# A change to a kernel

A Trainium2 kernel in Tile. Each change is traced through the code before it is run; then its result is given, and at the end why.

## The inputs

From the reference program:

~~~python
D_MODEL = 1024
BATCH = 1
SEQ = 256
DEPTH = 2
GRID_W = 64
CTX_LEN = 256
EPS = 1e-6
NEG_INF = -1e30
W_A = 256
W_B = 256
W_C = 256
W_D = 256
D_MIX = W_A + W_B + W_C + W_D
N_GROUPS = 4
GROUP_W = D_MIX // N_GROUPS
CONV_A = 3
CONV_B = 31
CHUNK = 128
H_C = 4
DH_C = W_C // H_C
H_D = 4
DH_D = W_D // H_D
WIN_R = 8
WIN_C = 16
OFF_A = 0
OFF_B = OFF_A + 3 * W_A
OFF_C = OFF_B + 2 * W_B
OFF_D = OFF_C + 2 * W_C
OFF_KV = OFF_D + W_D
IN_COLS = OFF_D + 3 * W_D
D_FF = 2816
N_EXPERTS = 8
TOP_K = 2
D_FF_EXPERT = 3584
MOE_BLOCK = 128
N_DENSE = (DEPTH + 1) // 2
N_MOE = DEPTH // 2
kernel_name = "hybrid_headgroup_dit_moe"
_drawn_inputs = setup_inputs
def setup_inputs(seed: int = 0) -> dict:
    key = jax.random.key(seed)
    ks = jax.random.split(key, 32)
    L = DEPTH
    def nrm(k, shape, scale):
        return jax.random.normal(k, shape, jnp.float32) * scale
    return {
        "x": nrm(ks[0], (BATCH, SEQ, D_MODEL), 1.0),
        "c": nrm(ks[1], (BATCH, D_MODEL), 1.0),
        "ctx": nrm(ks[2], (BATCH, CTX_LEN, D_MODEL), 1.0),
        "c_ctx": nrm(ks[3], (D_MODEL,), 1.0),
        "w_mod": nrm(ks[4], (L, D_MODEL, 6 * D_MODEL), 0.5 * D_MODEL ** -0.5),
        "b_mod": nrm(ks[5], (L, 6 * D_MODEL), 0.01),
        "norm1_g": 1.0 + nrm(ks[6], (L, D_MODEL), 0.1),
        "norm2_g": 1.0 + nrm(ks[7], (L, D_MODEL), 0.1),
        "w_in": nrm(ks[8], (L, D_MODEL, IN_COLS), D_MODEL ** -0.5),
        "conv_a_w": nrm(ks[9], (L, CONV_A, W_A), CONV_A ** -0.5),
        "conv_b_w": nrm(ks[10], (L, CONV_B, W_B), CONV_B ** -0.5),
        "conv_b_b": nrm(ks[11], (L, W_B), 0.02),
        "conv_ln_g": 1.0 + nrm(ks[12], (L, W_B), 0.1),
        "conv_ln_b": nrm(ks[13], (L, W_B), 0.1),
        "sgu_ln_g": 1.0 + nrm(ks[14], (L, W_C), 0.1),
        "sgu_ln_b": nrm(ks[15], (L, W_C), 0.1),
        "sgu_w": nrm(ks[16], (L, H_C, CHUNK, CHUNK), CHUNK ** -0.5),
        "sgu_b": 1.0 + nrm(ks[17], (L, H_C, CHUNK), 0.1),
        "rpb": nrm(ks[18], (L, H_D, 2 * WIN_R - 1, 2 * WIN_C - 1), 0.1),
        "group_g": 1.0 + nrm(ks[19], (L, D_MIX), 0.1),
        "w_out": nrm(ks[20], (L, D_MIX, D_MODEL), D_MIX ** -0.5),
        "ffn_w1": nrm(ks[21], (N_DENSE, D_MODEL, D_FF), D_MODEL ** -0.5),
        "ffn_w3": nrm(ks[22], (N_DENSE, D_MODEL, D_FF), D_MODEL ** -0.5),
        "ffn_w2": nrm(ks[23], (N_DENSE, D_FF, D_MODEL), D_FF ** -0.5),
        "router_w": nrm(ks[24], (N_MOE, D_MODEL, N_EXPERTS), D_MODEL ** -0.5),
        "router_b": nrm(ks[25], (N_MOE, N_EXPERTS), 0.01),
        "moe_w1": nrm(ks[26], (N_MOE, N_EXPERTS, D_MODEL, D_FF_EXPERT), D_MODEL ** -0.5),
        "moe_w3": nrm(ks[27], (N_MOE, N_EXPERTS, D_MODEL, D_FF_EXPERT), D_MODEL ** -0.5),
        "moe_w2": nrm(ks[28], (N_MOE, N_EXPERTS, D_FF_EXPERT, D_MODEL), D_FF_EXPERT ** -0.5),
        "final_g": 1.0 + nrm(ks[29], (D_MODEL,), 0.1),
    }
def setup_inputs(seed=0):
    import zlib
    import numpy as np
    out = dict(_drawn_inputs(seed))
    spreads = {}
    factors = {'conv_b_b': 5.878,
     'sgu_ln_g': 3.414,
     'sgu_ln_b': 3.205,
     'sgu_b': 3.734,
     'rpb': 8.0,
     'router_b': 6.232}
    for name, (base, spread) in spreads.items():
        noise = np.random.default_rng([zlib.crc32(name.encode()), seed]).standard_normal(out[name].shape)
        drawn = base * np.exp(spread * noise) if base else spread * noise
        out[name] = __import__('jax').numpy.asarray(drawn.astype(out[name].dtype))
    for name, factor in factors.items():
        out[name] = (out[name] * factor).astype(out[name].dtype)
    return out
~~~

## The kernel

This version passes the check below. Parts that the changes do not touch are left out, as marked.

~~~python
from contextlib import ExitStack
import concourse.bass as bass
import concourse.tile as tile
from concourse import mybir
from concourse.bass import ds
from concourse._compat import with_exitstack
F32 = mybir.dt.float32
F32R = mybir.dt.float32r
I32 = mybir.dt.int32
AF = mybir.ActivationFunctionType
OP = mybir.AluOpType
AX = mybir.AxisListType
P = 128
D = 1024
KD = 8
NFF = 22
NE = 8
NSL = 7
# ... lines 19 to 28 left out
def tile_hybrid_headgroup_dit_moe(ctx: ExitStack, tc: tile.TileContext, a, out: bass.AP):
    nc = tc.nc
    cp = ctx.enter_context(tc.tile_pool(name="cp", bufs=1))
    pp = ctx.enter_context(tc.tile_pool(name="pp", bufs=1, space=bass.MemoryType.PSUM))
# ... lines 33 to 39 stand in the diff
    oT = oM2 + M2N
    oR = oT + NTMP * 512
    def fa(o, *shape):
# ... lines 43 to 49 left out
            v = v.rearrange("p (a b c) -> p a b c", a=shape[0], b=shape[1])
        return v
    def ra(o, *shape):
# ... lines 53 to 59 stand in the diff
    xs = fa(0, 4, D)
    G = [fa(4096 + i * D, D) for i in range(4)]
    tmp_n = [0]
    def tmp(*shape):
        i = tmp_n[0] % NTMP
        tmp_n[0] += 1
        return fa(oT + i * 512, *shape)
# ... lines 67 to 76 stand in the diff
    chunks = []
    raw_of = {}
    raw_j = []
    def w_dma(n=None):
        while free_slots and st["dma"] < (len(plan) if n is None else n):
            j = st["dma"]
            o = free_slots.pop(0)
            raw_of[j] = o
            src = plan[j][1]
            nc.sync.dma_start(o, src() if callable(src) else src)
# ... lines 87 to 96 stand in the diff
            free_slots.remove(o)
    def w_split(n):
        while st["split"] < min(n, len(chunks) if LIM[0] is None else LIM[0]):
            i = st["split"]
            j, c = chunks[i]
            while raw_j and raw_j[0] < j and len(plan[raw_j[0]]) == 3:
                r = raw_j.pop(0)
                plan[r][2](raw_of[r].rearrange("p (a b) -> p a b", a=2))
                release(r)
            if j >= st["dma"]:
                w_dma()
            if j >= st["dma"]:
# ... lines 109 to 130 stand in the diff
    GRP = {"bg": 0, "cg": 1, "xa": 2, "ba": 3, "bgate": 4, "cu": 5, "cv": 6, "q": 7, "k": 8, "v": 9}
    def p_win(l, g):
        plan.append((("win", l, g), a["w_in"][l, GRP[g]]))
    def p_mod(l, n):
        for r in range(2):
            plan.append((("mod", l, n), a["w_mod"][l, n, r]))
    def p_modr(l, b):
        plan.append((("modr", l, b), a["w_modt"][l, b], lambda raw: mod_rows(l, b, raw)))
    def p_wout(l, order):
        for j in order:
            plan.append((("wout", l, j), a["w_out"][l, j]))
    ident = cp.tile([P, P], F32, name="ident")
    tri = cp.tile([P, P], F32, name="tri")
    ones = cp.tile([P, P], F32, name="ones")
    iota = cp.tile([P, 256], F32, name="iota")
    sel_ = cp.tile([P, 256], F32, name="sel")
    pv = cp.tile([P, 2, NPV], F32, name="pv")
    lc = cp.tile([P, 1280], F32, name="lc")
    cc = cp.tile([P, 8, 2], F32, name="cc")
    cs32 = cp.tile([P, 8, 32], F32, name="cs32")
    rw = cp.tile([P, 8, NE], F32, name="rw")
    rb = cp.tile([P, NE], F32, name="rb")
    modT = [cp.tile([P, 48, 2], F32, name=f"modT{l}") for l in range(2)]
    small = cp.tile([P, 272], F32, name="small")
    ti = cp.tile([P, 16], I32, name="ti")
# ... lines 156 to 168 left out
    def load_lc(l, eng):
        eng.dma_start(sgu_g, a["sgu_ln_g"][l:l + 1].to_broadcast([P, 256]))
        eng.dma_start(sgu_b, a["sgu_ln_b"][l:l + 1].to_broadcast([P, 256]))
        for h in range(4):
            eng.dma_start(sgu_bias[(h % 2) * 64:(h % 2) * 64 + 64, h // 2, :],
                                a["sgu_b"][l, h:h + 1].to_broadcast([64, P]))
        eng.dma_start(sgu_w, a["sgu_w"][l])
    bgs = []
    def pump(n=1):
        for _ in range(n):
            for g in list(bgs):
# ... lines 180 to 183 left out
    def drain(g):
        for _ in g:
# ... lines 186 to 205 left out
        for _ in range(n):
            nc.tensor.matmul(b[:, 0:P], ones, ones, start=True, stop=True)
    def mod_slice(l, n, want, each=None):
        kind, half = divmod(n, 2)
        ps = bank("acc" if n < 4 else "mm")
        for r in range(2):
# ... lines 212 to 215 left out
            raw = raw_of[j].rearrange("p (a b) -> p a b", a=4)
            for q in range(4):
                nc.tensor.matmul(ps[32 * q:32 * q + 32], cs32[:, 4 * r + q, :], raw[:, q], start=r == 0, stop=r == 1,
                                 skip_group_check=True)
# ... lines 220 to 243 left out
        for hf in range(2):
# ... lines 245 to 265 left out
    def g_row(l, blk, slot, s=LAT, late=False):
        bs = [bank(), bank()]
# ... lines 268 to 270 left out
        for hf in range(2):
# ... lines 272 to 277 left out
    class H:
        def __init__(self, h, l):
            self.h, self.l = h, l
        def cols(self, o, n):
            return H(self.h[:, :, o:o + n], self.l[:, :, o:o + n])
    def row_norm(tbs, xn_o):
        ss = sm(len(tbs))
# ... lines 285 to 293 left out
        for _ in norm_steps(*args):
# ... lines 295 to 310 left out
    def t_block(key, h, n, tag="mm"):
        ps = bank(tag)[:, 0:n]
        wh, wl = w_next(key)
# ... lines 314 to 316 left out
    class T_pair:
# ... lines 318 to 320 left out
        def go(self, b, *ks):
# ... lines 322 to 324 left out
            wh, wl = self.ws[b]
            for k in ks:
                mm3(self.ps[b], wh[:, k * P:k * P + P], wl[:, k * P:k * P + P], h.h[:, k], h.l[:, k], k == 0, k == KD - 1)
    def v_group(key, hs, tag="acc"):
        accs = [bank(tag)[:, 0:256] for _ in hs]
        for c in range(2):
            wh, wl = w_next(key)
# ... lines 332 to 337 left out
    class Mix:
# ... lines 339 to 344 left out
        def part(self, o, n=256):
# ... lines 346 to 348 left out
        def two(self, o, s):
# ... lines 350 to 384 left out
        def conv(self, acc, pad, name, b, nk, bias, k0=0, k1=None):
# ... lines 386 to 395 left out
        def ln_rows(self, src, dst):
            n = len(src)
            mv = sm(2 * n)
            for i in range(n):
                bs = sm(6)
# ... lines 401 to 493 left out
        def gen_d(self, streams, tag="acc"):
            items = [(s, p, qb) for p in range(2) for qb in range(2) for s in range(len(streams))]
# ... lines 496 to 530 left out
            def pv_(it):
# ... lines 532 to 537 left out
                for j in range(n):
                    v = kvs[j // 2][1]
                    for hh in range(2):
                        h = 2 * p_ + hh
                        nc.tensor.matmul(bk[hh * 64:hh * 64 + 64, qb * P:qb * P + P], v[:, j % 2, h * 64:h * 64 + 64],
                                         pts[it, hh][:, j * P:j * P + P], start=j == 0, stop=j == n - 1,
                                         skip_group_check=True)
# ... lines 545 to 574 left out
    def w_out(l, order, yn, mid=None):
        accs = [bank("acc") for _ in range(4)]
        n = 0
        for j in order[:3]:
            for c in range(2):
                k = 2 * j + c
                wh, wl = w_next(("wout", l, j))
# ... lines 582 to 590 left out
    def residual(accs, s, g, sq):
        ss = sm(4)
# ... lines 593 to 613 left out
    def hid(s, f):
# ... lines 615 to 617 left out
    HS = 8192
    def ffn13(h, first):
# ... lines 620 to 625 left out
        for f in range(NFF):
            if f == 0:
                ws = [w_next(("ffn13", f), b) for b in range(2)]
                ps = [bank() for _ in range(2)]
                for q in (LAT, CTX):
# ... lines 631 to 633 left out
                    for (wh, wl), p in zip(ws, ps):
                        for k in range(KD):
                            mm3(p[:, q * 256:q * 256 + 256], wh[:, k * P:k * P + P], wl[:, k * P:k * P + P],
                                hq.h[:, k], hq.l[:, k], k == 0, k == KD - 1)
                fin(*ps, f)
            else:
                p1, p3 = [t_block(("ffn13", f), h, 512) for _ in range(2)]
                fin(p1, p3, f)
    def ffn2(s):
        accs = []
        hs = {}
        def prep(f):
            if f >= NFF:
                return
            o = HS + (f % 3) * 512
            hh, hl = ra(o, 256), ra(o + 256, 256)
            nc.scalar.copy(hh, hid(s, f))
            nc.vector.tensor_sub(hl, hid(s, f), hh)
            hs[f] = (hh, hl)
# ... lines 653 to 655 left out
        accs += [bank("acc") for _ in range(4)]
        for f in range(NFF - 2):
            prep(f + 2)
            wh, wl = w_next(("ffn2", f // 2))
            hh, hl = hs.pop(f)
            for t in range(2):
                for hf in range(2):
                    mm3(accs[2 * t + hf], hh[:, t * P:t * P + P], hl[:, t * P:t * P + P],
                        wh[:, hf * 512:hf * 512 + 512], wl[:, hf * 512:hf * 512 + 512], f == 0, False)
            yield
        last_tile(("ffn2", NFF // 2 - 1), accs, [hs.pop(NFF - 2), hs.pop(NFF - 1)])
# ... lines 667 to 675 left out
    for i, g in enumerate(WIN0):
# ... lines 677 to 680 left out
    for _ in range(2):
# ... lines 682 to 684 left out
    for f in range(NFF):
        plan.append((("ffn13", f), a["ffn13"][f]))
# ... lines 687 to 692 left out
    for ps in range(2):
        for j in range(NFF // 2):
# ... lines 695 to 697 left out
            plan.append((("ffn2", j), a["ffn_w2"][j]))
    for g in ("cg", "xa", "k", "v", "bg"):
        p_win(1, g)
# ... lines 701 to 706 stand in the diff
        if p == 0:
            return a[w][0, i, r]
        o = (i * 2 + r) * P
        return lambda: a[w].rearrange("e i r p c -> e (i r p) c")[ds(expert_of[p](), 1), o:o + P].rearrange("e p c -> p (e c)")
    def p_moe(w, g):
        for r in range(2):
            plan.append(((w, *divmod(g, NSL)), moe_tile(w, *divmod(g, NSL), r)))
    for g in range(LAST + 2):
        if g <= LAST:
            ws = [("moe_w1", g), ("moe_w3", g), ("moe_w2", g - 1)]
            if g in (NSL, (NE - 1) * NSL):
                ws = ws[2:] + ws[:2]
            for w, h in ws:
                if h >= 0:
                    p_moe(w, h)
# ... lines 722 to 735 stand in the diff
    man = ctx.enter_context(ExitStack())
    man.enter_context(tc.manual_schedule())
    nc.sync.dma_start(cc, a["cc"])
    nc.sync.dma_start(xs[:, 2:4], a["x"][:, 2:4])
    nc.sync.dma_start(xs[:, 0:2], a["x"][:, 0:2])
    nc.scalar.dma_start(ident, a["cst"][:, 0:128])
    w_dma()
# ... lines 743 to 746 left out
    nc.scalar.activation(cs32[:, :, 0:2], cc, AF.Silu)
    g0 = [(CTX, 1), (LAT, 0)]
    XT = fa(oM1, 8, 512)
    hT = H(ra(0, 8, 512), ra(4096, 8, 512))
    xn0 = {}
    def flip_x(s, kk):
        b = bank()
        for i in range(2):
            for t in range(2):
                o = i * 256 + t * P
                k = 2 * kk + i
                nc.tensor.transpose(b[:, o:o + P], xn0[s][t][:, k * P:k * P + P], ident)
        nc.scalar.copy(XT[:, 2 * kk:2 * kk + 2, s * 256:s * 256 + 256], b.rearrange("p (a b) -> p a b", a=2))
    def modulate(*ks):
        hs = [tmp(512) for _ in ks]
        for k, h32 in zip(ks, hs):
# ... lines 763 to 770 left out
        for k, h32 in zip(ks, hs):
# ... lines 772 to 782 left out
    w_split(1)
# ... lines 784 to 786 left out
    w_split(2)
# ... lines 788 to 792 left out
    w_split(3)
# ... lines 794 to 796 left out
    w_split(4)
# ... lines 798 to 802 left out
    for i, g in enumerate(WIN0):
        key = ("win", 0, g)
# ... lines 805 to 845 left out
    assert all(o is not csb_slot for o in raw_of.values())
# ... lines 847 to 854 left out
    for _ in steps:
# ... lines 856 to 865 left out
    for f, _ in enumerate(f2):
# ... lines 867 to 871 left out
    h1l = H(ra(0, 8, 256), ra(2048, 8, 256))
    yn_c = H(ra(4096, 8, 256), ra(6144, 8, 256))
# ... lines 874 to 878 left out
    for f in range(EARLY):
        next(f2)
        if f >= EARLY - 2:
            for _ in range(4):
                next(steps, None)
    for _ in steps:
# ... lines 885 to 887 left out
    for g in WIN1:
        key = ("win", 1, g)
        if g == "cv":
            m1.evac_v(g, v_group(key, [h1l.cols(t * P, P) for t in range(2)], "mm"))
            pump()
        else:
            for b in range(2):
                m1.evac(g, b, t_block(key, h1l, 256))
                pump()
        if g == "ba":
            bgs.append(m1.gen_b(3))
        if g == "cu":
            bgs.append(m1.gen_c())
# ... lines 901 to 907 left out
    assert plan[raw_j[0]][0][0] == "moe_w1"
    kept.remove(csb_slot)
    free_slots.append(csb_slot)
    xn = res_norm(accs, CTX, G[3], oM2 + 3584)
    free_slots.append(fa(4096 + 2048, 2048))
    h1c = yn_c
    bias_fin = load_bias(1, oM2, oM2 + 2048, nc.gpsimd)
    free_slots.append(fa(0, 2048))
# ... lines 916 to 919 left out
    free_slots.append(fa(oM2 + 3584, 2048))
    for b in range(2):
        m1.evac("xa", b, t_block(("win", 1, "xa"), h1l, 256, "acc"))
    kc, vc = fa(oM2 + 2560, 2, 256), fa(oM2 + 3072, 2, 256)
    for b in range(2):
        ps = bank()
        wh, wl = w_next(("win", 1, "k"))
        for i, h in enumerate((h1l, h1c)):
            for k in range(KD):
                mm3(ps[:, i * 256:i * 256 + 256], wh[:, k * P:k * P + P], wl[:, k * P:k * P + P], h.h[:, k], h.l[:, k],
                    k == 0, k == KD - 1)
        nc.scalar.copy(m1.kT()[:, b], ps[:, 0:256])
        nc.scalar.copy(kc[:, b], ps[:, 256:512])
    accs = v_group(("win", 1, "v"), [h1l.cols(t * P, P) for t in range(2)] + [h1c.cols(t * P, P) for t in range(2)])
# ... lines 934 to 939 stand in the diff
        nc.tensor.matmul(b[:, 0:NE], modT[1][:, 24 + k, 1:2].to_broadcast([P, P]), rw[:, k, :], start=k == 0, stop=k == 7)
    nc.vector.tensor_add(rb, rb, b[:, 0:NE])
    nc.vector.tensor_tensor(rw, rw, modT[1][:, 32:40, 1:2].to_broadcast([P, 8, NE]), op=OP.mult)
    before = lc[:, 1024:1024 + NE * NE].rearrange("p (a b) -> p a b", a=NE)
    for e in range(NE):
        nc.vector.tensor_scalar(before[:, e], iota[:, 0:NE], float(e), None, op0=OP.is_lt)
    gd = m1.gen_d([(0, [(kc, vc), (m1.kT(), m1.v())], bias)], "mm")
    next(gd)
    yn1 = H(ra(0, 8, 256), ra(2048, 8, 256))
# ... lines 949 to 958 left out
    def mid(n):
        for _ in range((2, 2, 2, 1, 1, 0)[n - 1]):
# ... lines 961 to 963 left out
        if n == 3:
            m1.split_y(0, yn1)
            for o in (oM1 + 2048, oM1 + 4096, oM1 + 6144):
                free_slots.append(fa(o, 2048))
        if n == 5:
# ... lines 969 to 978 stand in the diff
    route = cp.tile([P, 9, 2, NE], F32, name="route")
    lg, rank, oh1, oh2, mk, gt, pos, t1 = [route[:, i] for i in range(8)]
    ss = sm(4)
    lps = bank("acc")
    xT = {}
    def turn(t, half):
        b = bank()
        for kk in range(4):
            k = 4 * half + kk
            nc.tensor.transpose(b[:, kk * P:kk * P + P], xs[:, 2 + t, k * P:k * P + P], ident)
        xT[t, half] = fa(oT + 3072 + (2 * t + half) * 512, 4, P)
        nc.scalar.copy(xT[t, half], b.rearrange("p (a b) -> p a b", a=4))
# ... lines 991 to 995 left out
    for t in range(2):
        for hf in range(2):
            tm = ybuf[hf]
# ... lines 999 to 1002 left out
            nc.scalar.activation(xn[:, t, c], x, AF.Square, accum_out=ss[:, 2 * t + hf:2 * t + hf + 1])
            turn(t, hf)
            if prev is not None:
                logits(*prev)
            prev = (t, hf)
    logits(*prev)
# ... lines 1009 to 1014 stand in the diff
        nc.vector.scalar_tensor_tensor(lg[:, t], lps[:, t * NE:t * NE + NE], r[:, t:t + 1], rb, op0=OP.mult, op1=OP.add)
    gr, eq = [ybuf[i][:, 0:2 * NE * NE].rearrange("p (t e j) -> p t e j", t=2, e=NE) for i in range(2)]
    for t in range(2):
        hi = lg[:, t][:, None, :].to_broadcast([P, NE, NE])
        lo = lg[:, t][:, :, None].to_broadcast([P, NE, NE])
        nc.vector.tensor_tensor(eq[:, t], hi, lo, op=OP.is_equal)
# ... lines 1021 to 1025 left out
    bk = bank("acc")
    nc.tensor.matmul(bk[:, 0:2 * NE], tri, mk.rearrange("p a b -> p (a b)"), start=True, stop=False, skip_group_check=True)
    nc.tensor.matmul(bk[:, NE:2 * NE], ones, mk[:, 0], start=False, stop=True, skip_group_check=True)
# ... lines 1029 to 1036 left out
    cnt = cp.tile([P, NE], I32, name="cnt")
    cmax = cp.tile([P, 1], I32, name="cmax")
    eidx, first_n, last_n = ti[:, 8:16], ti[:, 6:7], ti[:, 7:8]
    nc.vector.tensor_copy(first_n, bk[:, 2 * NE:2 * NE + 1])
    posp, gtp, over = lg, rank, mk[:, 0]
    def gates():
# ... lines 1043 to 1049 left out
        key, at, room, w1 = sm(NE), sm(NE), sm(NE), [iota[:, P + 64 * i:P + 64 * i + 64].rearrange("p (a b) -> p a b", a=NE) for i in range(2)]
        def keys():
            nc.vector.scalar_tensor_tensor(key, bk[:, 2 * NE:3 * NE], 8.0, iota[:, 0:NE], op0=OP.mult, op1=OP.subtract)
            nc.vector.tensor_scalar(key[:, 0:1], key[:, 0:1], 8192.0, None, op0=OP.add)
            for p, r in enumerate(RANK):
                nc.gpsimd.memset(at[:, p:p + 1], float(r))
                nc.gpsimd.memset(room[:, p:p + 1], 64.0 if p in NAT else 128.0)
        def ranks():
            nc.vector.tensor_tensor(w1[0], key[:, None, :].to_broadcast([P, NE, NE]), key[:, :, None].to_broadcast([P, NE, NE]),
                                    op=OP.is_gt)
            nc.vector.tensor_reduce(oh1[:, 0], w1[0], axis=AX.X, op=OP.add)
        def places():
            nc.vector.tensor_tensor(w1[0], oh1[:, 0][:, None, :].to_broadcast([P, NE, NE]),
                                    at[:, :, None].to_broadcast([P, NE, NE]), op=OP.is_equal)
        def pick(dst, src):
            nc.vector.tensor_tensor(w1[1], w1[0], src[:, None, :].to_broadcast([P, NE, NE]), op=OP.mult)
            nc.vector.tensor_reduce(dst, w1[1], axis=AX.X, op=OP.add)
        def numbers():
            pick(oh2[:, 0], iota[:, 0:NE])
            nc.vector.tensor_copy(eidx, oh2[:, 0])
        def counts():
            nc.vector.tensor_copy(oh2[:, 1], bk[:, 2 * NE:3 * NE])
            pick(over, oh2[:, 1])
            nc.vector.tensor_copy(last_n, over[:, NE - 1:NE])
# ... lines 1074 to 1079 left out
        def gate_halves():
            for hf in range(2):
                hp = slice(64 * hf, 64 * hf + 64)
                nc.scalar.copy(gn[hp], G[1][hp, 512 * hf:512 * hf + 512])
# ... lines 1084 to 1092 left out
    regs = {}
    def number(p):
        def get():
            if p not in regs:
                regs[p] = nc.values_load(eidx[0:1, p:p + 1], engines=(mybir.EngineType.SP,), min_val=0, max_val=NE - 1)
            return regs[p]
        return get
    def place(p):
        return ([x[:, t, p:p + 1] for t in range(2)] for x in ((posp, gtp) if p else (pos, gt)))
    def run(fs):
# ... lines 1103 to 1116 stand in the diff
                    nc.tensor.matmul(b, xn[:, t, k * P:k * P + P], o[t][:, 0:64], start=t == 0, stop=t == 1)
# ... lines 1118 to 1124 stand in the diff
            def product(k=k, v=v):
                v["b"] = bank()[:, 0:P]
                for t in range(2):
                    nc.tensor.matmul(v["b"], xn[:, t, k * P:k * P + P], o[t], start=t == 0, stop=t == 1)
            def high(k=k, v=v):
                sc, bi = modT[1][:, 32 + k, 1:2], modT[1][:, 24 + k, 1:2]
                v["h32"] = hbuf[k % len(hbuf)][:, 0:P]
                nc.scalar.activation(v["h32"], v["b"], AF.Identity, scale=sc, bias=bi)
                nc.scalar.activation(h.h[:, k], v["b"], AF.Identity, scale=sc, bias=bi)
            def low(k=k, v=v):
# ... lines 1135 to 1149 stand in the diff
    def plan_late(fs, at):
        for f, i in zip(fs, at):
            while len(agenda) <= i:
                agenda.append([])
            agenda[i].append(f)
    def moe_next(key):
        r = w_next(key)
        if agenda:
# ... lines 1158 to 1173 stand in the diff
        return j, raw_of[j].rearrange("p (a b) -> p a b", a=4)
# ... lines 1175 to 1213 stand in the diff
        yh, yl = ra(HS, 512), ra(HS + 512, 512)
        r = [lambda: nc.vector.scalar_tensor_tensor(ya, ya, g, gn, op0=OP.mult, op1=OP.mult), lambda: nc.scalar.copy(yh, ya), lambda: nc.vector.tensor_sub(yl, ya, yh)]
        for hf in range(2):
            hp = slice(64 * hf, 64 * hf + 64)
            for t in range(2):
                w = {}
                def product(hp=hp, t=t, w=w):
                    w[0] = bank()
                    nc.tensor.matmul(w[0], v[hp, t * P:t * P + P], yl[hp], start=True, stop=False)
                    nc.tensor.matmul(w[0], v[hp, t * P:t * P + P], yh[hp], start=False, stop=True)
                def add(hf=hf, t=t, w=w):
                    x = xs[:, 2 + t, 512 * hf:512 * hf + 512]
                    nc.vector.tensor_add(x, x, w[0])
                r += [product, add]
        return r
    def up(e, i, h, nxt):
        b1, b3 = bank(), bank()
        for w, b in (("moe_w1", b1), ("moe_w3", b3)):
            for c in range(4):
                wh, wl = nxt((w, e, i))
                for kk in range(2):
                    k = 2 * c + kk
                    mm3(b, h.h[:, k], h.l[:, k], wh[:, kk * 512:kk * 512 + 512], wl[:, kk * 512:kk * 512 + 512],
                        k == 0, k == 7)
            if w == "moe_w1":
                s = sbuf[i % 2]
                nc.scalar.activation(s, b1, AF.Silu)
        nc.vector.tensor_mul(s, s, b3)
        return s
    def flip(g, s):
        b = bank()
        for j in range(4):
            nc.tensor.transpose(b[:, j * P:j * P + P], s[:, j * P:j * P + P], ident)
        o = HT + (g % 2) * 1024
        hh, hl = ra(o, 512), ra(o + 512, 512)
        nc.scalar.copy(hh, b)
        nc.vector.tensor_sub(hl, b, hh)
        return hh, hl
    def down(e, i, hth, ya, nxt):
        hh, hl = hth
        for c in range(4):
            wh, wl = nxt(("moe_w2", e, i))
            for jj in range(2):
                j = c // 2 * 2 + jj
                mm3(ya[c % 2], hh[:, j * P:j * P + P], hl[:, j * P:j * P + P], wh[:, jj * 512:jj * 512 + 512],
                    wl[:, jj * 512:jj * 512 + 512], i == 0 and j == 0, i == NSL - 1 and j == 3)
    def scatter(ya, v, g, o2=HS):
        r = []
        for hf in range(2):
            c = slice(hf * 512, hf * 512 + 512)
            o = (HS, o2)[hf]
            yh, yl = ra(o, 512), ra(o + 512, 512)
            w = {}
            def weigh(hf=hf, c=c):
                nc.vector.scalar_tensor_tensor(ya[hf], ya[hf], g, G[1][:, c], op0=OP.mult, op1=OP.mult)
            def high(hf=hf, yh=yh):
                nc.scalar.copy(yh, ya[hf])
            def low(hf=hf, yh=yh, yl=yl):
                nc.vector.tensor_sub(yl, ya[hf], yh)
            r += [weigh, high, low]
            for t in range(2):
                def product(t=t, yh=yh, yl=yl, w=w):
                    w[t] = bank()
                    nc.tensor.matmul(w[t], v[:, t * P:t * P + P], yl, start=True, stop=False)
                    nc.tensor.matmul(w[t], v[:, t * P:t * P + P], yh, start=False, stop=True)
                def add(t=t, c=c, w=w):
                    nc.vector.tensor_add(xs[:, 2 + t, c], xs[:, 2 + t, c], w[t])
                r += [product, add]
# ... lines 1282 to 1298 stand in the diff
    SC = [2, 6, 6, 14, 15, 18, 19]
    SCAT = SC + [x + 20 for x in SC]
    GATH = [0] + [9 + 8 * k + d for k in range(KD) for d in (0, 1, 1)]
# ... lines 1302 to 1422 stand in the diff
        def nxt(key):
            w, _, i = key
            n = wd["n"]
            wd["n"] += 1
            c = n % 2
            if c == 0:
                r = rest_r[0]
                flat = a[w].rearrange("e i r p c -> e (i r p) c")
                nc.sync.dma_start(raws[(n // 2) % 2],
# ... lines 1432 to 1438 stand in the diff
        return nxt
    rest_r = [0]
    rv = nc.values_load(cmax[0:1, 0:1], min_val=0, max_val=256)
    with tc.If(rv > 0):
        for p in range(NE):
            nc.vector.tensor_scalar(posp[:, :, p], posp[:, :, p], 64.0 if p in NAT else 128.0, None, op0=OP.subtract)
        cf = route[:, 8, 0]
        with tc.For_i(0, NE, 1) as reg:
            ov = nc.values_load(cnt[0:1, 0:1], min_val=0, max_val=256)
            with tc.If(ov > 0):
                ev = nc.values_load(eidx[0:1, 0:1], min_val=0, max_val=NE - 1)
                o = one_hot(0)
                for t in range(2):
                    nc.vector.tensor_scalar(o[t], iota[:, 0:P], posp[:, t, 0:1], None, op0=OP.is_equal)
                run(gather(0, o))
                yb = [bank("acc") for _ in range(2)]
                nxt = rest_next(ev)
                for i in range(NSL):
                    s = up(0, i, hg[0], nxt)
                    hth = flip(i, s)
                    down(0, i, hth, yb, nxt)
                v, gg = slots(0, o, [gtp[:, t, 0:1] for t in range(2)])
                run(scatter(yb, v, gg))
# ... lines 1462 to 1467 left out
        for t in range(2):
            for hf in range(2):
                ends(t, hf)
    r = inv_rms(ss)
# ... lines 1472 to 1475 left out
def _lay(inp):
    import numpy as np
    g = {k: np.asarray(v) for k, v in inp.items()}
# ... lines 1479 to 1494 left out
    for name in PV:
# ... lines 1496 to 1500 left out
        pvs.append(v.reshape(P, 2, -1))
# ... lines 1502 to 1512 left out
    st = np.clip(col - 8, 0, 48)[:, None]
# ... lines 1514 to 1543 left out
~~~

## The check

Each version is built for the chip and then run in the instruction-level simulator with its race detector on. The run must end, and the outputs must be finite and agree with the reference within bounds. A version can fail by a data race, a semaphore race, a deadlock, NaN or inf, wrong values, a read of memory that it has not written, or a refusal by the build. The simulator fills memory that was never written with NaN and refuses most reads of bytes that still belong to an earlier tile. Tile gives a tile its slot at its first write; tiles of one tag take their slots in the order in which the code first writes them, while other ready work may be reordered; a deadlock over slots is found when the kernel is built.

## Change 1, to the kernel above

~~~diff
--- before.py
+++ after.py
@@ -33,7 +33,10 @@
     NR = 4
     NTMP = 10
     M1N, M2N = 4672, 5632
-    RA = cp.tile([P, 17920], F32R, name="RA")
+    def piece(i, dt=F32R):
+        return cp.tile([P, RW[i]], dt, name=f"R{i}", tag=f"R{i}", bufs=1)
+    RO, RW = (0, 4096, 8192, 9728, 11776, 13824, 15872), (4096, 4096, 1536, 2048, 2048, 2048, 2048)
+    RA = [piece(i) for i in range(7)]
     FA = cp.tile([P, 8192 + M1N + M2N + NTMP * 512 + NR * 2048], F32, name="FA")
     oM1 = 8192
     oM2 = oM1 + M1N
@@ -53,7 +56,9 @@
         n = 1
         for s in shape:
             n *= s
-        v = RA[:, o:o + n]
+        i = max(i for i in range(7) if RO[i] <= o)
+        assert o + n <= RO[i] + RW[i]
+        v = RA[i][:, o - RO[i]:o - RO[i] + n]
         if len(shape) == 2:
             v = v.rearrange("p (a b) -> p a b", a=shape[0])
         return v
@@ -67,10 +72,10 @@
     def bank(tag="mm"):
         return pp.tile([P, 512], F32, tag=tag, name=tag, bufs=4)
     W_O = 9728
-    NW = [4]
+    NW = 4
     LESS = [3]
     LIM = [None]
-    wbuf = [(ra(W_O + i * 2048, 1024), ra(W_O + i * 2048 + 1024, 1024)) for i in range(4)]
+    wbuf = []
     plan = []
     free_slots = [fa(oR + i * 2048, 2048) for i in range(NR)]
     st = {"dma": 0, "split": 0, "use": 0}
@@ -87,10 +92,25 @@
             st["dma"] += 1
     def release(j):
         o = raw_of.pop(j)
-        if o not in kept:
+        if not any(o is x for x in kept):
             free_slots.append(o)
         w_dma()
     kept = []
+    lent = []
+    def lend(*pieces):
+        for i in pieces:
+            RA[i] = piece(i, F32)
+            for o in range(0, RW[i], 2048):
+                t = RA[i][:, o:o + 2048]
+                lent.append(t)
+                kept.append(t)
+                free_slots.append(t)
+        w_dma()
+    def take_back(*pieces):
+        for t in lent:
+            assert not any(t is x for x in list(raw_of.values()) + free_slots)
+        for i in pieces:
+            RA[i] = piece(i)
     def keep(o):
         kept.append(o)
         if o in free_slots:
@@ -109,22 +129,17 @@
                 break
             o = raw_of[j]
             raw = o[:, c * 1024:c * 1024 + 1024]
-            if i >= len(wbuf):
-                wbuf.append(wbuf[i - NW[0]])
-            wh, wl = wbuf[i]
+            wh, wl = [ra(W_O + i % NW * 2048 + k * 1024, 1024) for k in range(2)]
+            wbuf.append((wh, wl))
             nc.scalar.copy(wh, raw)
             nc.vector.tensor_sub(wl, raw, wh)
             st["split"] += 1
             if c == 1:
                 release(j)
-    def w_more(wh, wl):
-        assert st["split"] >= NW[0] and len(wbuf) == st["split"]
-        wbuf.append((wh, wl))
-        NW[0] += 1
     def w_next(key, less=0):
         i = st["use"]
         assert plan[chunks[i][0]][0] == key, (plan[chunks[i][0]][0], key)
-        w_split(i + NW[0] - less - LESS[0])
+        w_split(i + NW - less - LESS[0])
         assert i < st["split"]
         st["use"] += 1
         return wbuf[i]
@@ -701,6 +716,8 @@
     p_wout(1, (1, 2, 0, 3))
     LAST = NE * NSL - 1
     NAT = (1, 3, 5)
+    TWO = (0, NE - 1)
+    RAW = NAT + TWO
     RANK = (0, 7, 1, 6, 2, 5, 3, 4)
     expert_of = {}
     def moe_tile(w, p, i, r):
@@ -722,14 +739,13 @@
         else:
             p_moe("moe_w2", g - 1)
     for j, entry in enumerate(plan):
-        if entry[0][0] in ("modr", "mod") or entry[0][0].startswith("moe") and entry[0][1] in NAT:
+        if entry[0][0] in ("modr", "mod") or entry[0][0].startswith("moe") and entry[0][1] in RAW:
             raw_j.append(j)
         else:
             chunks += [(j, 0), (j, 1)]
     def first_chunk(p):
         return [plan[j][0][1] == p and plan[j][0][0].startswith("moe") for j, _ in chunks].index(True)
-    LIM[0] = first_chunk(0)
-    ring = wbuf[0:4]
+    LIM[0] = first_chunk(2)
     spare = [fa(4096, 2048), fa(4096 + 2048, 2048)]
     free_slots += spare
     kept += spare
@@ -934,6 +950,9 @@
     m1.evac_v("v", accs[0:2])
     for t in range(2):
         nc.scalar.copy(vc[:, t], accs[2 + t])
+    RA[1] = piece(1, F32)
+    free_slots += [RA[1][:, 0:2048], RA[1][:, 2048:4096]]
+    w_dma()
     mod_rows_end(1, 16, 24, LAT, "norm2_g")
     b = bank()
     for k in range(KD):
@@ -969,10 +988,11 @@
             m1.split_y(3, yn1)
     accs = w_out(1, (1, 2, 0, 3), yn1, mid)
     free_slots.append(fa(oM1, 2048))
+    lend(3, 4, 5, 6, 0)
     ctx.enter_context(tc.manual_schedule())
     sbuf = ybuf = [lc[:, i * 512:i * 512 + 512] for i in range(2)]
     hbuf = [lc[:, 1024 + i * P:1024 + i * P + P] for i in range(2)]
-    HG, HT = 0, 6144
+    HG, HT = 0, 2048
     xn = fa(oT, 2, D)
     pvf = pv.rearrange("p a b -> p (a b)")
     oh = [[x[:, t * P:t * P + P] for t in range(2)] for x in (pvf, sel_)]
@@ -1009,6 +1029,7 @@
     g2_out = g_row(1, 40, 1, late=True)
     r = inv_rms(ss)
     free_slots.append(fa(oT + 3072, 2048))
+    w_dma()
     for t in range(2):
         nc.scalar.activation(xn[:, t], xs[:, 2 + t], AF.Copy, scale=r[:, t:t + 1])
     for t in range(2):
@@ -1103,14 +1124,16 @@
         for f in fs:
             f()
     hts, hg = {}, {}
-    gsb = cp.tile([P, NE], F32, name="gsb")
+    gsb = cp.tile([P, NE + 1], F32, name="gsb")
     hns = [ybuf[0].rearrange("p (a b) -> p a b", a=8)] + [fa(4096, 8, 64)] * (NE - 1)
+    hn_2 = ybuf[1].rearrange("p (a b) -> p a b", a=8)
+    oh_2 = hbuf
     sn = [fa(4096 + 512 + i * 256, 256) for i in range(2)]
     gn = fa(oT + 2560, 512)
     hidn = [fa(oT + 2048 + i * 256, 256) for i in range(2)]
-    def gather(e, o, nat=False):
+    def gather(e, o, nat=False, part=0):
         if nat:
-            hn = hns[e]
+            hn = hn_2 if part else hns[e]
             def product(k):
                 b = bank()[:, 0:64]
                 for t in range(2):
@@ -1118,7 +1141,7 @@
                 nc.scalar.activation(hn[:, k], b, AF.Identity, scale=modT[1][:, 32 + k, 1:2], bias=modT[1][:, 24 + k, 1:2])
             nothing = lambda: None
             return [f for k in range(KD) for f in (lambda k=k: product(k), nothing, nothing)]
-        h = hg[e] = H(ra(HG + e % 2 * 2048, 8, P), ra(HG + e % 2 * 2048 + 1024, 8, P))
+        h = hg[e] = H(ra(HG, 8, P), ra(HG + 1024, 8, P))
         steps = []
         for k in range(KD):
             v = {}
@@ -1135,15 +1158,16 @@
                 nc.vector.tensor_sub(h.l[:, k], v["h32"], h.h[:, k])
             steps += [product, high, low]
         return steps
-    def slots(e, o_, gcol):
+    def slots(e, o_, gcol, part=0):
         b = bank()
         for t in range(2):
             nc.tensor.transpose(b[:, t * P:t * P + P], o_[t], ident)
         for t in range(2):
             nc.tensor.matmul(b[:, 256:257], o_[t], gcol[t], start=t == 0, stop=t == 1)
-        v = ra(HS + 1024 + (e % 2) * 256, 256)
+        v = ra(HS + 1024 + (e + part) % 2 * 256, 256)
         nc.scalar.copy(v, b[:, 0:256])
-        g = gsb[:, e:e + 1]
+        c = NE if part else e
+        g = gsb[:, c:c + 1]
         nc.vector.tensor_copy(g, b[:, 256:257])
         return v, g
     agenda = []
@@ -1158,16 +1182,7 @@
             run(agenda.pop(0))
         return r
     def raw_tile(key):
-        if key[1] in (0, NE - 1):
-            i = st["use"]
-            assert i == st["split"]
-            j = chunks[i][0]
-            for c in range(2):
-                if i + c >= len(wbuf):
-                    wbuf.append(wbuf[i + c - NW[0]])
-            st["use"] = st["split"] = i + 2
-        else:
-            j = raw_j.pop(0)
+        j = raw_j.pop(0)
         assert plan[j][0] == key
         if j >= st["dma"]:
             w_dma()
@@ -1175,39 +1190,47 @@
     def step():
         if agenda:
             run(agenda.pop(0))
-    def up_nat(p, i):
-        b1, b3 = bank(), bank()
-        hn = hns[p]
-        for w, b in (("moe_w1", b1), ("moe_w3", b3)):
+    def up_nat(p, i, two):
+        bs = [bank(), bank()]
+        ss = []
+        for w, b in zip(("moe_w1", "moe_w3"), bs):
             for r in range(2):
                 j, raw = raw_tile((w, p, i))
                 for q in range(4):
                     k = 4 * r + q
-                    for c in range(2):
-                        nc.tensor.matmul(b[64 * c:64 * c + 64, 0:256], hn[:, k], raw[:, q, 256 * c:256 * c + 256],
-                                         start=k == 0, stop=k == 7, skip_group_check=True)
+                    for n, hn in enumerate((hns[p], hn_2)[0:1 + two]):
+                        for c in range(2):
+                            nc.tensor.matmul(b[64 * c:64 * c + 64, 256 * n:256 * n + 256], hn[:, k],
+                                             raw[:, q, 256 * c:256 * c + 256], start=k == 0, stop=k == 7,
+                                             skip_group_check=True)
                     if q % 2:
                         step()
                 release(j)
             if w == "moe_w1":
-                s = sn[i % 2]
-                nc.scalar.activation(s, b1[:, 0:256], AF.Silu)
-        nc.vector.tensor_mul(s, s, b3[:, 0:256])
-        return s
-    def flip_nat(g, s):
-        b = bank()
-        for j in range(2):
-            nc.tensor.transpose(b[:, j * P:j * P + P], s[:, j * P:j * P + P], ident)
-        nc.scalar.copy(hidn[g % 2], b[:, 0:256])
-        return hidn[g % 2]
-    def down_nat(p, i, hid, ya):
+                for n in range(1 + two):
+                    ss.append(sn[n if two else i % 2])
+                    nc.scalar.activation(ss[n], b[:, 256 * n:256 * n + 256], AF.Silu)
+        for n in range(1 + two):
+            nc.vector.tensor_mul(ss[n], ss[n], b[:, 256 * n:256 * n + 256])
+        return ss
+    def flip_nat(g, ss, two):
+        hs = []
+        for n, s in enumerate(ss):
+            b = bank()
+            for j in range(2):
+                nc.tensor.transpose(b[:, j * P:j * P + P], s[:, j * P:j * P + P], ident)
+            hs.append(hidn[n if two else g % 2])
+            nc.scalar.copy(hs[n], b[:, 0:256])
+        return hs
+    def down_nat(p, i, hs, yas):
         for r in range(2):
             j, raw = raw_tile(("moe_w2", p, i))
             for jj in range(2):
-                for hf in range(2):
-                    nc.tensor.matmul(ya[64 * hf:64 * hf + 64, :], hid[:, jj * P + 64 * r:jj * P + 64 * r + 64],
-                                     raw[:, 2 * hf + jj], start=i == 0 and r == 0 and jj == 0,
-                                     stop=i == NSL - 1 and r == 1 and jj == 1, skip_group_check=True)
+                for hid_, ya in zip(hs, yas):
+                    for hf in range(2):
+                        nc.tensor.matmul(ya[64 * hf:64 * hf + 64, :], hid_[:, jj * P + 64 * r:jj * P + 64 * r + 64],
+                                         raw[:, 2 * hf + jj], start=i == 0 and r == 0 and jj == 0,
+                                         stop=i == NSL - 1 and r == 1 and jj == 1, skip_group_check=True)
                 step()
             release(j)
     def scatter_nat(ya, v, g):
@@ -1282,17 +1305,17 @@
         return r
     def one_hot(e):
         return oh[e % 2]
-    def fetch(e, nat):
-        o = one_hot(e)
+    def fetch(e, nat, part=0):
+        o = oh_2 if part else one_hot(e)
         def hot():
             for t, c in enumerate(list(place(e))[0]):
                 if nat:
                     nc.vector.tensor_scalar(o[t].rearrange("p (a b) -> p a b", a=2),
-                                            iota[:, 0:64][:, None, :].to_broadcast([P, 2, 64]), c, None, op0=OP.is_equal)
+                                            iota[:, 64 * part:64 * part + 64][:, None, :].to_broadcast([P, 2, 64]), c, None,
+                                            op0=OP.is_equal)
                 else:
                     nc.vector.tensor_scalar(o[t], iota[:, 0:P], c, None, op0=OP.is_equal)
-        return [hot] + gather(e, o, nat)
-    w_more(ra(4096, 1024), ra(5120, 1024))
+        return [hot] + gather(e, o, nat, part)
     run(fetch(0, True))
     for p in range(1, NE):
         expert_of[p] = number(p)
@@ -1302,121 +1325,106 @@
     GATH_1 = [24] + [28 + 6 * k + d for k in range(KD) for d in (0, 1, 1)]
     SCAT_N = [2, 6, 6, 14, 15, 18, 19, 34, 35, 38, 39]
     ya = {}
-    def lower(g, nat):
+    def lower(g, nat, two=False):
         e1, i1 = divmod(g, NSL)
         if i1 == 0:
-            ya[e1] = bank("acc") if nat else [bank("acc") for _ in range(2)]
+            ya[e1] = [bank("acc") for _ in range(1 + two if nat else 2)]
         if nat:
             down_nat(e1, i1, hts.pop(g), ya[e1])
         else:
             down(e1, i1, hts.pop(g), ya[e1], moe_next)
         if i1 == 4:
-            sl[0] = slots(e1, one_hot(e1), list(place(e1))[1])
+            gc = list(place(e1))[1]
+            sl[:] = [slots(e1, one_hot(e1), gc)] + ([slots(e1, oh_2, gc, 1)] if two else [])
         if i1 == NSL - 1 and 0 < e1 < NE - 2:
             scat(e1, nat)
     def scat(e1, nat):
-        plan_late((scatter_nat if nat else scatter)(ya[e1], *sl[0]), SCAT_N if nat else SCAT)
-    def body(g, nat):
+        plan_late(scatter_nat(ya[e1][0], *sl[0]) if nat else scatter(ya[e1], *sl[0]), SCAT_N if nat else SCAT)
+    def body(g, nat, two=False):
         e, i = divmod(g, NSL)
-        s = up_nat(e, i) if nat else up(e, i, hg[e], moe_next)
+        s = up_nat(e, i, two) if nat else up(e, i, hg[e], moe_next)
         if g and g - 1 in hts:
-            lower(g - 1, nat if i else e - 1 in NAT)
-        if g == 0 and not nat:
-            plan_late([lambda: hts.update({0: flip(0, s)})], [3])
-        else:
-            hts[g] = flip_nat(g, s) if nat else flip(g, s)
-    sl = [None]
+            lower(g - 1, nat if i else e - 1 in RAW, two)
+            if i == 0 and 1 < e < NE - 1 and nat:
+                lend(3, 4, 5, 6)
+        hts[g] = flip_nat(g, s, two) if nat else flip(g, s)
+    sl = []
     def state():
-        return dict(st), dict(raw_of), list(free_slots), list(wbuf), dict(hts), dict(ya), list(sl), list(raw_j), dict(regs)
+        return dict(st), dict(raw_of), list(free_slots), list(raw_j), dict(hts), dict(ya), dict(regs), list(agenda)
     def back(x):
-        for d, v in zip((st, raw_of, hts, ya, regs), (x[0], x[1], x[4], x[5], x[8])):
+        for d, v in zip((st, raw_of, hts, ya, regs), (x[0], x[1], x[4], x[5], x[6])):
             d.clear()
             d.update(v)
-        for l, v in zip((free_slots, wbuf, sl, raw_j), (x[2], x[3], x[6], x[7])):
+        for l, v in zip((free_slots, raw_j, agenda), (x[2], x[3], x[7])):
             l[:] = v
-    def scat_now(p, nat, more=None):
-        at = [0, 1, 2, 3, 4, 3, 5, 3, 6, 3, 7] if nat else [0, 1, 2, 3, 4, 3, 5, 1, 2, 3, 4, 6, 5, 7]
-        plan_late(scatter_nat(ya[p], *sl[0]) if nat else scatter(ya[p], *sl[0], HG), at)
+    def scat_now(p, more=None):
+        at = [0, 1, 2, 3, 4, 3, 5, 3, 6, 3, 7]
+        for n, (y, (v, g)) in enumerate(zip(ya[p], sl)):
+            plan_late(scatter_nat(y, v, g), [8 * n + x for x in at])
         if more is not None:
-            plan_late(more, [4, 5, 6, 7])
+            plan_late(more, [8 * len(sl) + x for x in (-4, -3, -2, -1)])
         for fs in agenda:
             run(fs)
         del agenda[:]
-    def first_place(nat):
-        assert st["use"] == st["split"] == LIM[0] == first_chunk(0)
-        LIM[0] = first_chunk(2)
-        if not nat:
-            first = fetch(0, False)
-            first[0]()
-            w_split(st["use"] + NW[0])
-            hbuf.extend([ybuf[i][:, j * P:j * P + P] for i in range(2) for j in range(2)])
-            run(first[1:])
-            del hbuf[2:]
+    def first_place(two):
+        if two:
+            run(fetch(0, True, 1))
         plan_late(gates(), range(2, 22))
         plan_late(fetch(1, True), GATH_1)
         for i in range(NSL):
-            body(i, nat)
-        lower(NSL - 1, nat)
+            body(i, True, two)
+        lower(NSL - 1, True, two)
         for fs in agenda:
             run(fs)
         del agenda[:]
-        scat_now(0, nat)
-    fn = nc.values_load(first_n[0:1, 0:1], min_val=0, max_val=256)
-    saved, ends_at, limit = state(), [], LIM[0]
-    with tc.If(fn > 64) as cmp:
-        first_place(False)
-    ends_at.append(state())
-    back(saved)
-    LIM[0] = limit
-    with cmp.Else():
-        first_place(True)
-    ends_at.append(state())
-    for x in (0, 1, 2, 3, 7):
-        u, v = (list(y[x].items()) if isinstance(y[x], dict) else y[x] for y in ends_at)
-        assert len(u) == len(v) and all(c is d or c == d or isinstance(c, tuple) and c[0] == d[0] and c[1] is d[1]
-                                        for c, d in zip(u, v)), x
+        scat_now(0)
+    def either(count, way):
+        n = nc.values_load(count[0:1, 0:1], min_val=0, max_val=256)
+        saved, ends_at = state(), []
+        with tc.If(n > 64) as cmp:
+            way(True)
+        ends_at.append(state())
+        back(saved)
+        with cmp.Else():
+            way(False)
+        ends_at.append(state())
+        for x in range(4):
+            u, v = (list(y[x].items()) if isinstance(y[x], dict) else y[x] for y in ends_at)
+            assert len(u) == len(v) and all(c is d or c == d or isinstance(c, tuple) and c[0] == d[0] and c[1] is d[1]
+                                            for c, d in zip(u, v)), x
+    either(first_n, first_place)
+    take_back(0)
     regs.clear()
-    LIM[0] = first_chunk(NE - 1)
+    LIM[0] = None
     for g in range(NSL, (NE - 1) * NSL):
         e, i = divmod(g, NSL)
         if i == 0:
-            if e < NE - 2:
-                plan_late(fetch(e + 1, e + 1 in NAT), GATH)
-            else:
-                plan_late(fetch(e + 1, False), [0] + [9 + 4 * k + d for k in range(KD) for d in (0, 1, 1)])
-                plan_late(fetch(e + 1, True), [45] + [49 + 4 * k + d for k in range(KD) for d in (0, 1, 1)])
+            plan_late(fetch(e + 1, e + 1 in RAW), GATH)
         body(g, e in NAT)
         if e in NAT and i == NSL - 1:
-            w_split(st["use"] + NW[0])
+            take_back(3, 4, 5, 6)
+            w_split(st["use"] + NW)
     lower((NE - 1) * NSL - 1, False)
     for fs in agenda:
         run(fs)
     del agenda[:]
+    lend(3, 4, 5, 6)
     fg, xg, sq, ss = fa(0, D), fa(oR + 4096, 2, D), fa(oR + 6144, 2, D), sm(4)
     def ends(t, hf):
         c = slice(hf * 512, hf * 512 + 512)
         nc.scalar.activation(sq[:, t, c], xs[:, 2 + t, c], AF.Square, accum_out=ss[:, 2 * t + hf:2 * t + hf + 1])
         nc.gpsimd.tensor_tensor(xg[:, t, c], xs[:, 2 + t, c], fg[:, c], op=OP.mult)
-    def last_place(nat):
-        assert st["use"] == LIM[0] == st["split"]
+    def last_place(two):
         scat(NE - 2, False)
-        if not nat:
-            LIM[0] = None
-            run(fetch(NE - 1, False)[:1])
-            w_split(st["use"] + NW[0])
+        if two:
+            run(fetch(NE - 1, True, 1))
         for i in range(NSL):
-            body((NE - 1) * NSL + i, nat)
-        lower(LAST, nat)
+            body((NE - 1) * NSL + i, True, two)
+        lower(LAST, True, two)
         nc.gpsimd.dma_start(fg, a["final_g"].to_broadcast([P, D]))
-        scat_now(NE - 1, nat, [lambda t=t, hf=hf: ends(t, hf) for hf in range(2) for t in range(2)])
-    ln = nc.values_load(last_n[0:1, 0:1], min_val=0, max_val=256)
-    saved, limit = state(), LIM[0]
-    with tc.If(ln > 64) as cmp:
-        last_place(False)
-    back(saved)
-    LIM[0] = limit
-    with cmp.Else():
-        last_place(True)
+        scat_now(NE - 1, [lambda t=t, hf=hf: ends(t, hf) for hf in range(2) for t in range(2)])
+    either(last_n, last_place)
+    take_back(3, 4, 5, 6)
     raws = [fa(oR, 2048), fa(oR + 2048, 2048)]
     wd = {"n": 0}
     def rest_next(reg):
@@ -1432,7 +1440,7 @@
                                   flat[ds(reg, 1), (i * 2 + r) * P:(i * 2 + r + 1) * P].rearrange("e p c -> p (e c)"))
                 rest_r[0] ^= 1
             raw = raws[(n // 2) % 2][:, c * 1024:c * 1024 + 1024]
-            wh, wl = ring[n % 4]
+            wh, wl = [ra(W_O + n % 4 * 2048 + k * 1024, 1024) for k in range(2)]
             nc.scalar.copy(wh, raw)
             nc.vector.tensor_sub(wl, raw, wh)
             return wh, wl
~~~

### Trace

1. The diff, in order:
   - `RA` becomes seven one-buffer pieces, tags R0 to R6, and `ra` gains a bounds assert.
   - `wbuf` is filled at each split. `release` compares by `is`. `lend` and `take_back` retype pieces.
   - `w_more` goes. `RAW` = places 0, 1, 3, 5, 7, and `LIM` = first chunk of place 2.
   - Piece 1 becomes F32 raw slots after `v_group`. Pieces 3 to 6 and 0 are lent after `w_out`.
   - HT moves to 2048, `gsb` gains a column, and two extra `w_dma` calls are added to the main flow.
   - `gather`, `slots` and `fetch` gain `part`. `up_nat` and `flip_nat` gain `two`, and `down_nat` takes lists `hs` and `yas`.
   - The two Ifs now choose one or two 64-slot halves. `rest_next` uses `ra(W_O + ...)`.

2. Space and bounds. 4096+4096+1536+4*2048 = 17920, the old width, so SBUF grows only by the one `gsb` column. `ra(0,8,512)` fills piece 0 and `ra(4096,8,512)` fills piece 1. HS + (f%3)*512 ends at 9728, the end of piece 2. Weight pairs at 9728 + i*2048 match pieces 3 to 6. HT gives 2048 and 3072, each 1024 wide, ending at 4096; HG uses 0 to 2048. The assert holds for every printed call.

3. Is a stale view of piece 1 used after retyping? `h1c = yn_c` lives there, and its last printed reader is `v_group(("win", 1, "v"), ...)`, directly before `RA[1] = piece(1, F32)`. `yn1` is in piece 0. The old HT at 6144 and the `w_more` area are gone. No printed line reads the old piece 1 later.

4. Lending after `w_out`. `LIM[0] = first_chunk(2)` stops splits at the last w_out chunk, so no split weight is alive in pieces 3 to 6, and `yn1` has had its last reader. `lend` makes 4 + 2 slots, and `w_dma()` pops them at once, so the first writes lie before the If. They hold tiles near the front of place 0's 7*6 = 42. `kept` keeps them from returning, so `take_back(0)` finds none in `raw_of` or `free_slots`.

5. Middle trips. At g=13, `take_back(3,4,5,6)` precedes `w_split`; place 1 was raw, so no chunk was live. At g=21, place 3, i=0, `lower(20, False)` reads the last place-2 chunks and then `lend(3,4,5,6)` follows. Could a chunk of place 4 already be split? Its first tile lies about 40 tiles ahead of a ring of under twenty slots, so it is not loaded and the split loop's `break` is taken. The lent tiles are used well before g=27. g=35 to 41 repeats this. After `lower(48)` all chunks are used, and more than twenty tiles still remain to fill the four lent slots. At the end `take_back` finds nothing outstanding.

6. Pieces 3 to 6, retyped last, are first written inside the rest loop. `gsb` is likewise created outside an If and first written inside it by `slots`. How the builder treats the slot wait there is not shown, and no printed line makes a cycle.

7. Second-half buffers. `hn_2` is `ybuf[1]` while `hns[0]` is `ybuf[0]`, and place 7 uses `fa(4096,...)`. `oh_2` is two 128-wide pieces of `lc` at 1024; `before` and the high-part buffers share those bytes only at earlier points in program order. `slots` writes v at (e+part)%2. For place 7, part 1 takes offset 0, which place 6 used; place 6's scatter ends by step 39, before i1 == 4. `sn[n]` and `hidn[n]` are rewritten only after the previous flip and `lower`. These are ordered by their tile dependencies.

8. PSUM in `down_nat`: `for hid_, ya in zip(hs, yas)` uses a separate bank for each half, and `hf` selects partitions 0-63 or 64-127, which are different quadrants. Each bank-and-quadrant holds one open group. That is sound.

9. PSUM in `up_nat` with `two`: do the two halves share a bank? The output is `b[64 * c:64 * c + 64, 256 * n:256 * n + 256]`. n=0 is columns 0-255 and n=1 is columns 256-511 of the same 2 KiB bank, for the same partitions, with `start=k == 0` on both. By hand for c=0:
   - k=0, n=0: start clears the bits of bank b in quadrants 0 and 1, writes columns 0-255 and sets their bits.
   - k=0, n=1: start again clears the whole bank in those quadrants, columns 0-255 included, then writes columns 256-511.
   - k=1, n=0: start is False and the bits of columns 0-255 are clear, so the product overwrites the k=0 partial sum.
   - k=1, n=1: the bits are set, so it adds.
   - k=2 to 7: both add.

   The Trainium skill's PSUM page states exactly this: a second first-matmul in one bank and quadrant clears the first group's bits, and its next matmul overwrites with no error. Partitions 64-127 do the same for c=1.

10. Does anything rescue it? `skip_group_check=True` silences the group check and does not change the bits. No line restores the k=0 product. `s` for n=0 is made from 7 of 8 contraction blocks, in both w1 and w3, for every i. The result is finite and goes through Silu, `down_nat` and the scatter into `xs`. About an eighth of the contraction is missing for up to 64 tokens of an expert, far beyond rounding.

11. Is the same pattern elsewhere in passing lines? `ffn13` at f=0 finishes q's eight k before the other q, `slots` finishes its transposes before the one-column group, and `gen_d` runs each column group to its stop. The old `up_nat` had one group per quadrant. The interleaving is new.

12. When is it reached? `tc.If(n > 64)` on `first_n`, the count of expert 0 (its key gets 8192, so it is always first), and on `last_n`, the rank-4 expert at place 7. 256 tokens times 2 over 8 experts averages 64, with a spread from shared shifts and the bias. The first test is close to even, and the second adds some chance. With both counts at most 64 only the sound single-half path runs. The counts cannot be formed from the page.

13. Weighing. Piece lifetimes, ring asserts and bounds close. The only definite fault is the interleaved pair of groups in one bank, certain once either branch is taken. Neither a race nor NaN arises: overwritten data are finite and ordered. The forecast is wrong values, tempered by the chance that neither count exceeds 64.

Verdict before the run: it gives wrong values (chance of passing: 37 in 100).

### Result

The version read memory that it had not written, or went out of bounds.

~~~text
RuntimeError: Attempt to read data for sbuf tensor gsb_5880 (id: 38) accessed memory that's uninitialized
~~~

## Trying a fix

The message names `gsb`, read before it is written. `either(last_n, last_place)` traces `last_place(True)` first. Its `lower` refills `sl` with place 7's pairs, columns 7 and 8 of `gsb`. `back(saved)` then restores `ya` but not `sl`, because the change dropped `list(sl)` from `state()` and `sl` from `back`. The Else branch opens with `scat(NE - 2, False)`, so `*sl[0]` gives `weigh` column 7, which only the branch not taken has written at that point; it also gives place 7's `v`. A repair has to hand both branches place 6's pair, and saving and restoring `sl` does that. Separately, step 9's two open groups in one bank are a real fault of the same change in the other branch, so the second half's start flag is mended too.

~~~diff
--- before.py
+++ after.py
@@ -1202,5 +1202,5 @@
                         for c in range(2):
                             nc.tensor.matmul(b[64 * c:64 * c + 64, 256 * n:256 * n + 256], hn[:, k],
-                                             raw[:, q, 256 * c:256 * c + 256], start=k == 0, stop=k == 7,
+                                             raw[:, q, 256 * c:256 * c + 256], start=k == 0 and n == 0, stop=k == 7,
                                              skip_group_check=True)
                     if q % 2:
@@ -1351,10 +1351,10 @@
     sl = []
     def state():
-        return dict(st), dict(raw_of), list(free_slots), list(raw_j), dict(hts), dict(ya), dict(regs), list(agenda)
+        return dict(st), dict(raw_of), list(free_slots), list(raw_j), dict(hts), dict(ya), dict(regs), list(agenda), list(sl)
     def back(x):
         for d, v in zip((st, raw_of, hts, ya, regs), (x[0], x[1], x[4], x[5], x[6])):
             d.clear()
             d.update(v)
-        for l, v in zip((free_slots, raw_j, agenda), (x[2], x[3], x[7])):
+        for l, v in zip((free_slots, raw_j, agenda, sl), (x[2], x[3], x[7], x[8])):
             l[:] = v
     def scat_now(p, more=None):
~~~

The Else branch now scatters place 6 with the column and `v` that place 6 wrote. In `up_nat` only the first half clears a quadrant's bits; the second half's k=0 product finds them clear and overwrites, and later products add. No tile, slot or bank count changes. What remains is a fault hidden behind the stop, such as left-out lines of `gates` that use `hbuf` or `ybuf[1]` after place 0's second fetch. A pass is the likelier outcome. Chance of passing: 84 in 100.

The patched version passed the check.

The run confirms that restoring `sl` cures the refused `gsb` read; the patched version was not run on a chip. It adds no ordering and gives up no part of the change. The `start=k == 0 and n == 0` hunk follows from step 9, but no run tested it alone, and nothing shows that a two-half branch ran, so the pass does not prove it. The forecast's worry about `gates` was a guess at left-out lines.

## Why change 1 failed

The deciding rule comes from the code: a build-time value that the first traced branch changes, and that the second reads before setting it and needs as it was before the If, must be rewound between the two, because the second branch is traced from whatever the first left in it. Before the change, `state()` held `list(sl)` and `back` restored it from `x[6]`.

A chip would be harmed too. Place 6's result would be weighted by leftover bytes and scattered through the odd-parity `v`, last written for place 5.

The second fault has its own rule, stated by the Trainium skill's PSUM page: of two groups open in one bank and quadrant, only the first matmul issued there may clear the bits. The old `up_nat` had one group per quadrant.

The trace in hindsight. No step visited the `state()`/`back()` hunk; step 1 omits it. Step 7 followed place 6's scatter only as far as buffer parity and never asked which pair `*sl[0]` names in the second branch. The diff prints both the removal of `list(sl)` and the unconditional `scat(NE - 2, False)`.

Step 12's "only the sound single-half path runs" is false: that path at place 7 is the failing one. Step 13 is false for the same reason where it calls the interleaved groups "the only definite fault": the stale pair is a second definite fault, and it reads bytes that were never written. Step 7's claim that the high-part buffers use the bytes of `oh_2` "only at earlier points" is also false, because the gathers for places 2, 4 and 6 use `hbuf` after place 0's second half, and the rest loop uses it after place 7; the later uses are overwrites in program order and did not cause this failure. Step 6 noted that `slots` first writes `gsb`, but did not ask it per column or per branch.

The finding of steps 9 and 10 still stands for the failing version, by the Trainium skill's PSUM page, and the patched version mends it. The reported read shows the Else branch taken at `last_n`. Whether the two-half branch ran at `first_n` is not shown, so no run shows the effect of that fault.

To carry over. When two runtime branches are traced one after the other with saved build state, list every Python variable the first branch rebinds or changes in place, as `sl[:] =` does, and check that each one the second reads before setting, and needs as it was before the If, is restored.
